# A change to a kernel

A Trainium2 kernel in Tile. Each change is traced through the code before it is run; then its result is given, and at the end why.

## The inputs

From the reference program:

~~~python
D_MODEL = 2048
BATCH = 1
SEQ = 256
DEPTH = 1
D_RNN = 2048
N_RNN_BLOCKS = 8
RNN_BLOCK = D_RNN // N_RNN_BLOCKS
CONV_WIDTH = 4
LRU_C = 8.0
N_Q_HEADS = 32
N_KV_HEADS = 4
HEAD_DIM = 64
Q_GROUP = N_Q_HEADS // N_KV_HEADS
WINDOW = 128
ATTN_BLOCK = 128
ROPE_THETA = 10000.0
D_FF = 4 * D_MODEL
RMS_EPS = 1e-6
NEG_INF = -1e30
IN_SPLITS = (D_RNN, D_RNN, N_Q_HEADS * HEAD_DIM, N_KV_HEADS * HEAD_DIM, N_KV_HEADS * HEAD_DIM, D_MODEL, D_MODEL)
IN_OFFSETS = tuple(int(o) for o in np.cumsum(IN_SPLITS)[:-1])
D_IN = int(sum(IN_SPLITS))
Q_CHUNK = 128
A_CONFIGS = ((128, 1), (512, 4), (2048, 16))
N_A_GROUPS = len(A_CONFIGS)
A_HEADS_PER_GROUP = 4
A_HEADS = N_A_GROUPS * A_HEADS_PER_GROUP
A_BLOCK = 128
B_HEADS = 8
MOBA_BLOCK = 256
MOBA_TOPK = 3
C_KV_HEADS = 3
C_GROUP = 4
C_HEADS = C_KV_HEADS * C_GROUP
CMP_STRIDE = 16
CMP_LEN = 2 * CMP_STRIDE
CMP_HIDDEN = 128
SLC_BLOCK = 64
SLC_TOPN = 16
WIN = 512
FORCE_SCORE = 1e9
N_HEADS = A_HEADS + B_HEADS + C_HEADS
def setup_inputs(seed=0):
    out = dict(first_inputs(seed))
    for name, value in second_inputs(seed + 1).items():
        if name != "x":
            out[name + "_2"] = value
    return out
def setup_inputs(seed=0):
    import zlib
    import numpy as np
    out = dict(_drawn_inputs(seed))
    spreads = {}
    factors = {'b_rg_a': 8.0,
     'b_rg_x': 8.0,
     'attn_sinks': 3.353,
     'norm_attn_2': 4.933,
     'conv_b_2': 6.184,
     'norm_mlp_2': 5.65}
    for name, (base, spread) in spreads.items():
        noise = np.random.default_rng([zlib.crc32(name.encode()), seed]).standard_normal(out[name].shape)
        drawn = base * np.exp(spread * noise) if base else spread * noise
        out[name] = __import__('jax').numpy.asarray(drawn.astype(out[name].dtype))
    for name, factor in factors.items():
        out[name] = (out[name] * factor).astype(out[name].dtype)
    return out
~~~

## The kernel

This version passes the check below. Parts that the changes do not touch are left out, as marked.

~~~python
import math
from contextlib import ExitStack
import numpy as np
import concourse.bass as bass
import concourse.tile as tile
from concourse import mybir
from concourse.masks import make_identity
from concourse._compat import with_exitstack
F32 = mybir.dt.float32
F32R = mybir.dt.float32r
I32 = mybir.dt.int32
AF = mybir.ActivationFunctionType
ALU = mybir.AluOpType
PSUM = bass.MemoryType.PSUM
D, S, P, DH = 2048, 256, 128, 64
EPS = 1e-6
NEG = -1e30
BIG = 3.0e38
A_W, B_W = 2304, 1536
C_BASE = A_W + B_W
FF2 = 5632
A_CONFIGS = ((128, 1), (512, 4), (2048, 16))
FF2_PARTS = (6, 6, 5, 5)
GELU_C = math.sqrt(2.0 / math.pi)
PAIRED = ([(o, k) for k in range(5) for o in range(2)] + [(0, 5), (0, 6), (0, 7), (1, 5), (1, 6), (1, 7)])
MADE_AT = (0, 1, 2, 3, 4, 6, 7, 8)
PC = {}
_n = 0
for _name, _w in (("g_mix_pre", 16), ("g_mix_post", 16), ("g_mlp_pre", 16), ("g_mlp_post", 16),
                  ("g_attn2", 16), ("g_mlp2", 16), ("g_final", 16), ("conv_w", 64), ("conv_b", 16),
                  ("b_rg_a", 16), ("b_rg_x", 16), ("lam", 16), ("conv2_w", 264), ("conv2_b", 88),
                  ("inv_freq", 1), ("sgn", 1)):
    PC[_name] = _n
    _n += _w
NPC = _n
def q_heads(j):
    return (j, 8 + j) if j < 8 else (8 + j, 16 + j)
def ar(a, n):
    return np.arange(a, a + n)
def head_cols(base, heads):
    return np.concatenate([ar(base + h * DH, DH) for h in heads])
def make_plan():
    plan = []
    def group(key, src, cols, kps):
        for kp in kps:
            plan.append((src, [key], 2 * kp, cols))
    def tall(name, src, kts):
        blocks = [((name, m), kt) for m in range(12, 16) for kt in kts]
        for i in range(0, len(blocks), 8):
            plan.append((src, blocks[i:i + 8], None, None))
    def paired(g0, g1, src, cols0, cols1):
        for o, kp in PAIRED:
            group((g0, g1)[o], src, (cols0, cols1)[o], (kp,))
    paired(("yr", 0), ("yr", 1), "w_in", ar(2048, 512), ar(2560, 512))
    for g in range(2, 4):
        group(("yr", g), "w_in", ar(2048 + 512 * g, 512), range(8))
    def around_gates(key, cols, n):
        for kp in range(8):
            group(key, "w_in", cols, (kp,))
            if n >= 0 and kp in (1, 4):
                k = n + (kp == 4)
                plan.append((("w_rg", k), [("rg", k)], 0, ar(0, 512)))
    for g in range(4):
        group(("xr", g), "w_in", ar(512 * g, 512), range(8))
        cols = np.concatenate([head_cols(4096, q_heads(j)) for j in range(4 * g, 4 * g + 4)])
        around_gates(("q", g), cols, 2 * g - 2)
    around_gates(("kv", 0), ar(6144, 512), 6)
    for g in range(4):
        group(("gr", g), "w_in", ar(6656 + 512 * g, 512), range(8))
        group(("pr", g), "w_rnn_proj", ar(512 * g, 512), range(8))
    for g in range(4):
        group(("ga", g), "w_in", ar(8704 + 512 * g, 512), range(8))
        group(("pa", g), "w_attn_proj", ar(512 * g, 512), range(8))
    for g in range(3):
        group(("wo", g), "w_out", ar(512 * g, 512), range(8))
    tall("wo", "w_out", range(16))
    for c in range(4):
        if c == 0:
            paired(("up", 0, 0), ("up", 0, 1), "w_mlp_up", ar(0, 512), ar(512, 512))
        for g in range(2 if c == 0 else 0, 4):
            group(("up", c, g), "w_mlp_up", ar(2048 * c + 512 * g, 512), range(8))
        for g in range(4 if c < 3 else 3):
            group(("dn", c, g), "w_mlp_down", ar(512 * g, 512), range(8 * c, 8 * c + 8))
    tall("dn", "w_mlp_down", range(48, 64))
    qc, kvc = C_BASE, C_BASE + 768
    def kv(i, h):
        return ar(kvc + i * 192 + h * DH, DH)
    c0 = np.concatenate([kv(0, 0), kv(0, 1), kv(0, 2), kv(1, 0), kv(1, 1), kv(1, 2), kv(2, 0), kv(4, 0)])
    c1 = np.concatenate([kv(2, 1), kv(4, 1), kv(2, 2), kv(4, 2), ar(qc, 256)])
    c2 = ar(qc + 256, 512)
    cv = np.concatenate([ar(kvc + 3 * 192, 192), ar(kvc + 5 * 192, 192), ar(kvc + 1152, 36)])
    paired(("c", 0), ("c", 1), "w_in_2", c0, c1)
    group(("c", 2), "w_in_2", c2, range(8))
    group(("cv", 0), "w_in_2", cv, range(8))
    for g in range(3):
        group(("a", g), "w_in_2", ar(768 * g, 512), range(8))
    av = np.concatenate([ar(768 * g + 512, 256) for g in range(3)])
    for g in range(2):
        group(("av", g), "w_in_2", av[384 * g:384 * g + 384], range(8))
    group(("b", 0), "w_in_2", ar(A_W, 512), range(8))
    group(("b", 1), "w_in_2", ar(A_W + 512, 512), range(8))
    group(("bv", 0), "w_in_2", ar(A_W + 1024, 512), range(8))
    for g in range(2):
        group(("wo2", g), "w_out_2", ar(512 * g, 512), (5, 6, 7, 0, 1, 2))
    for g in range(2):
        group(("wo2", g), "w_out_2", ar(512 * g, 512), (3, 4))
    for g in range(2, 4):
        group(("wo2", g), "w_out_2", ar(512 * g, 512), range(8))
    i0 = 0
    for c, n in enumerate(FF2_PARTS):
        for i in range(i0, i0 + n):
            group(("up2", i), "w_up_2", np.concatenate([ar(256 * i, 256), ar(FF2 + 256 * i, 256)]), range(8))
        e = i0 + n
        for g, kps in ((0, range(i0, e - 1)), (1, range(i0, e - 2)), (0, (e - 1,)), (1, (e - 2, e - 1)),
                       (2, range(i0, e)), (3, range(i0, e if c < 3 else i0))):
            group(("dn2", c, g), "w_down_2", ar(512 * g, 512), kps)
        i0 += n
    tall("dn2", "w_down_2", range(2 * (i0 - n), 2 * i0))
    return plan
PLAN = make_plan()
KIND = ["big" if c[3] is None or len(c[3]) == 512 else c[1][0][0] for c in PLAN]
NBIG = KIND.count("big")
SPLIT_AHEAD, RAW_BUFS = 4, 4
NHALF = 60
SLOT_NS = 2600.0
WARM = (9, 6, 6)
SIDE_NS = 500.0
BUDGET = 0.92
class Meter:
    def __init__(self, engine, fixed, rate):
        self.engine, self.fixed, self.rate, self.ns = engine, fixed, rate, 0.0
    def __getattr__(self, name):
        f = getattr(self.engine, name)
        def call(*args, **kw):
            out = kw.get("out", args[0] if args else None)
            n = 1
            for d in out.shape[1:]:
                n *= d
            self.ns += self.fixed + n * self.rate * (2 if name == "tensor_tensor_scan" else 1)
            return f(*args, **kw)
        return call
@with_exitstack
def two_block_kernel(ctx, tc, xT, pos, wbig, wcv, wav, par, sinks, tblT, onehot, tmask, mask1,
                     cmask, cw1, cw2, cpe, out):
    nc = tc.nc
    DVE, ACT, POOL, PE = nc.vector, nc.scalar, nc.gpsimd, nc.tensor
    DVE, ACT = Meter(DVE, 70.0, 1.05), Meter(ACT, 180.0, 0.84)
    const = ctx.enter_context(tc.tile_pool(name="const", bufs=1))
    ring = ctx.enter_context(tc.tile_pool(name="ring", bufs=1))
    halves = ctx.enter_context(tc.tile_pool(name="halves", bufs=NHALF))
    misc = ctx.enter_context(tc.tile_pool(name="misc", bufs=1))
    psum = ctx.enter_context(tc.tile_pool(name="psum", bufs=1, space=PSUM))
    dram = ctx.enter_context(tc.tile_pool(name="dram", bufs=1, space=bass.MemoryType.DRAM))
    ctx.enter_context(tc.manual_schedule())
    uid = [0]
    def nm(s):
        uid[0] += 1
        return f"{s}_{uid[0]}"
    def half(dt=F32, shape=(P, 2, S)):
        return halves.tile(list(shape), dt, tag="half", name=nm("half"))
    def mt(shape, tag, bufs=1, dt=F32):
        return misc.tile(shape, dt, tag=tag, bufs=bufs, name=nm(tag))
    def ps(tag, bufs):
        return psum.tile([P, 512], F32, tag=tag, bufs=bufs, name=nm(tag))
    def b2(ap):
        return ap[:, None, :].to_broadcast([P, 2, S])
    NS = len(PLAN)
    crit, pre, post, work = ([[] for _ in range(NS + 32)] for _ in range(4))
    first, last = {}, {}
    nmat = {}
    for i, (_, blocks, k0, _) in enumerate(PLAN):
        for bl in blocks:
            key = bl if k0 is not None else bl[0]
            first.setdefault(key, i)
            last[key] = i
            nmat[key] = nmat.get(key, 0) + (2 if k0 is not None else 1)
    tall_keys = {bl[0] for _, blocks, k0, _ in PLAN if k0 is None for bl in blocks}
    side, reuse, prev = {}, {}, None
    turns = ([], [])
    for _, blocks, k0, _ in PLAN:
        for bl in blocks:
            key = bl if k0 is not None else bl[0]
            if key not in side:
                side[key] = 1 - side[prev] if prev else 0
                turns[side[key]].extend([key] * (1 if key in tall_keys else 2))
            prev = key
    for turn in turns:
        for key, again in zip(turn, turn[2:] + [None] * 2):
            reuse.setdefault(key, first[again] if again else NS + 31)
    par_t = const.tile([P, NPC], F32, name="par_t")
    pos_i = half(I32, (P, S))
    snk = const.tile([P, 32], F32, name="snk")
    nsnk = const.tile([P, 32], F32, name="nsnk")
    msk1 = const.tile([P, S], F32, name="msk1")
    cmk = const.tile([P, 2, 2, 16], F32, name="cmk")
    ident = const.tile([P, P], F32, name="ident")
    identS = const.tile([P, P], F32, name="identS")
    ones = const.tile([P, 1], F32, name="ones")
    x3 = [mt([P, 3, S], "x3", 2) for _ in range(2)]
    CQ, SQ, CK = (x3[0][:, i, :] for i in range(3))
    SK, nz, rst = (x3[1][:, i, :] for i in range(3))
    hba = const.tile([P, 16], F32, name="hba")
    hbx = const.tile([P, 16], F32, name="hbx")
    c4 = const.tile([P, 16], F32, name="c4")
    nc4 = const.tile([P, 16], F32, name="nc4")
    halfpi = const.tile([P, 1], F32, name="halfpi")
    pads = [const.tile([P, 2, 260], F32, name=f"pad{i}") for i in range(2)]
    u_dram = dram.tile([32, 384], F32, name="u_dram")
    def col(name, i=0):
        c = PC[name] + i
        return par_t[:, c:c + 1]
    x_in = [half() for _ in range(8)]
    NG = PC["conv_w"]
    nc.scalar.dma_start(par_t[:, :NG], par[:, :NG])
    warm = const.tile([P, 1], F32, name="warm")
    DVE.memset(warm, 0.0)
    ACT.activation(warm, warm, AF.Copy)
    raws, highs, splits, srcs = {}, {}, {}, []
    cnt = {"big": 0, "cv": 0, "av": 0}
    for k, c in zip(KIND, PLAN):
        srcs.append((k, cnt[k], 512 if k == "big" else len(c[3])))
        cnt[k] += 1
    def halved(i):
        return (slice(0, 1), slice(1, 2)) if i == 0 else (slice(0, 2),)
    def issue_dma(i):
        if i >= NS:
            return
        k, n, w = srcs[i]
        t = ring.tile([P, 2, 512], F32, tag="raw", bufs=RAW_BUFS, name=nm("raw"))
        ap = {"big": wbig, "cv": wcv, "av": wav}[k][n]
        for a in halved(i):
            nc.sync.dma_start(t[:, a, :w], ap[:, a, :])
        raws[i] = t
    def issue_high(i):
        if i >= NS:
            return
        w = srcs[i][2]
        highs[i] = H = ring.tile([P, 2, 512], F32R, tag="wH", bufs=SPLIT_AHEAD + 1, name=nm("wH"))
        for a in halved(i):
            ACT.activation(H[:, a, :w], raws[i][:, a, :w], AF.Copy)
    def issue_low(i):
        if i >= NS:
            return
        w = srcs[i][2]
        t, H = raws.pop(i), highs.pop(i)
        L = ring.tile([P, 2, 512], F32R, tag="wL", bufs=SPLIT_AHEAD, name=nm("wL"))
        for a in halved(i):
            DVE.tensor_tensor(L[:, a, :w], t[:, a, :w], H[:, a, :w].bitcast(F32), op=ALU.subtract)
        splits[i] = (H, L)
        issue_dma(i + RAW_BUFS)
    for k in range(8):
        nc.sync.dma_start(x_in[k], xT[:, 2 * k:2 * k + 2, :])
        for i in range(2 * k, min(2 * k + 2, RAW_BUFS)):
            issue_dma(i)
    nhigh = nlow = 0
    POOL.memset(ones, 1.0)
    make_identity(nc, ident)
    DVE.tensor_scalar(identS, ident, 9.0 / 64.0, None, op0=ALU.mult)
    POOL.memset(halfpi, math.pi / 2)
    for t in pads:
        POOL.memset(t[:, :, 0:4], 0.0)
    def keep_warm(n):
        t = ps("sc", 2)
        for _ in range(n):
            PE.matmul(t[:, :P], ident, ident, start=True, stop=True)
    keep_warm(WARM[0])
    def split_act(src, H, L, scale=None):
        s = 1.0 if scale is None else scale
        ACT.activation(H, src, AF.Copy, scale=s)
        Hf = H.bitcast(F32)
        if scale is None:
            DVE.tensor_tensor(L, src, Hf, op=ALU.subtract)
        else:
            DVE.scalar_tensor_tensor(L, src, s, Hf, op0=ALU.mult, op1=ALU.subtract)
    class SumSq:
        def __init__(self):
            self.acc = None
            self.tail = []
        def add(self, src, tail=False):
            t = half(shape=src.shape)
            ACT.activation(t, src, AF.Square)
            if tail:
                self.tail.append(t)
            elif self.acc is None:
                self.acc = t
            elif len(src.shape) == 2:
                POOL.tensor_tensor(self.acc[:, 0, :], self.acc[:, 0, :], t, op=ALU.add)
            else:
                POOL.tensor_tensor(self.acc, self.acc, t, op=ALU.add)
        def fold(self):
            POOL.tensor_tensor(self.acc[:, 0, :], self.acc[:, 0, :], self.acc[:, 1, :], op=ALU.add)
        def stats(self):
            self.ps = ps("sc", 2)
            tiles = [self.acc[:, 0, :]] + self.tail
            for i, t in enumerate(tiles):
                for b in range(2):
                    PE.matmul(self.ps[:, b:b + 1], t[:, b * P:(b + 1) * P], ones, start=i == 0 and b == 0,
                              stop=i == len(tiles) - 1, skip_group_check=True)
        def rsqrt(self):
# ... lines 300 to 311 left out
        def bcast(self):
            self.pr = ps("sc", 2)
            for b in range(2):
                PE.matmul(self.pr[:, b * P:(b + 1) * P], self.y[:, b:b + 1].to_broadcast([P, P]), identS,
                          start=True, stop=True)
        def finish(self):
            self.R, self.rT = mt([P, S], "R", 2), mt([P, 2], "rT", 2)
            ACT.activation(self.R, self.pr[:, :S], AF.Copy)
            DVE.tensor_scalar(self.rT, self.y, 9.0 / 64.0, None, op0=ALU.mult)
    def norm_at(s, ss, after=None):
        pre[s].append(ss.fold)
        post[s].append(ss.stats)
        pre[s + 1].append(ss.rsqrt)
        post[s + 1].append(ss.bcast)
        pre[s + 2].insert(0, ss.finish)
        if after:
            pre[s + 2].insert(1, after)
    banks, rhs, done = {}, {}, {}
    moving = {"cv": 420, "av": 384, "bv": 512}
    def product(o, w, x, first_, last_):
        PE.matmul(o, w[0], x[0], start=first_, stop=False, skip_group_check=True)
        PE.matmul(o, w[0], x[1], start=False, stop=False, skip_group_check=True)
        PE.matmul(o, w[1], x[0], start=False, stop=last_, skip_group_check=True)
    def matmuls(i):
        _, blocks, k0, _ = PLAN[i]
        HL = splits.pop(i)
        for n, bl in enumerate(blocks if k0 is None else blocks * 2):
# ... lines 339 to 348 left out
            if k0 is None:
                w = [t.rearrange("p a b -> p (a b)")[:, n * P:(n + 1) * P] for t in HL]
                product(bk[0][:, :S], w, x, f, l)
                continue
            for m in range(0 if kind in moving else (2 if kind == "kv" else 4)):
                product(bk[m // 2][:, (m % 2) * S:(m % 2 + 1) * S], [t[:, n, m * P:(m + 1) * P] for t in HL], x,
                        f and m % 2 == 0, l)
            if kind == "kv" or kind in moving:
                for b in range(2):
                    if kind == "kv":
                        o, wc, st = bk[1][:, b * S:(b + 1) * S], slice(S, 512), f and b == 0
                    else:
                        o, wc, st = bk[b][:, :moving[kind]], slice(0, moving[kind]), f
                    product(o, [t[:, b * P:(b + 1) * P] for t in x], [t[:, n, wc] for t in HL], st, l)
    def on_evac(key, fn, at=None, need=NS + 31, table=None, rest=None):
        def run():
            for b, t in enumerate(banks.pop(key)):
                yield from fn(b, t)
            if rest:
                yield need
                for b in range(2):
                    yield from rest(b)
        s = last[key] + 1 if at is None else at
        if table:
            table[s].append(lambda: [None for _ in run()])
        else:
            work[s].append((min(need, reuse[key]), run))
    def on_work(s, need, run):
        work[s].append((need, run))
    queue = []
    def run_queue(due, until=0.0):
        queue.sort(key=lambda q: q[0])
        while queue and (queue[0][0] <= due or max(DVE.ns, ACT.ns) < until):
            need = next(queue[0][1], StopIteration)
            if need is StopIteration:
                queue.pop(0)
            elif need is not None:
                queue[0][0] = need
                queue.sort(key=lambda q: q[0])
    def view(t):
        return t.rearrange("p (a t) -> p a t", a=2)
# ... lines 390 to 392 left out
    def prod1(k):
        H, L = h1[k]
        for m in range(2):
            split_act(x_in[k][:, m, :], H[:, m, :], L[:, m, :], col("g_mix_pre", 2 * k + m))
        ss1.add(x_in[k])
    for k in range(8):
        crit[MADE_AT[k]].append(lambda k=k: prod1(k))
    def pick(lst):
        return lambda key, kt: (lst[kt // 2][0][:, kt % 2, :], lst[kt // 2][1][:, kt % 2, :])
    for kind in ("yr", "xr", "q", "kv", "gr", "ga"):
        rhs[kind] = pick(h1)
    def setup_pos():
# ... lines 405 to 471 left out
    def t5_build():
        oh = half(shape=(32, 384))
        tb = mt([32, 32], "t5b")
        mk = half(shape=(32, 384))
        nc.sync.dma_start(oh, onehot)
        nc.sync.dma_start(tb, tblT)
        nc.sync.dma_start(mk, tmask)
        return oh, tb, mk
    t5 = {}
    pre[10].append(lambda: t5.update(x=t5_build()))
    def t5_mm():
        oh, tb, mk = t5["x"]
        t5["ps"] = p = ps("sc", 2)
        PE.matmul(p[:32, :384], tb, oh, start=True, stop=True)
    def t5_out():
        oh, tb, mk = t5["x"]
        DVE.tensor_tensor(oh, t5["ps"][:32, :384], mk, op=ALU.add)
        POOL.dma_start(u_dram, oh)
    post[14].append(t5_mm)
    pre[15].append(t5_out)
    def bias_tile(h):
        t = half(shape=(P, S))
        nc.sync.dma_start(t, bass.AP(tensor=u_dram.tensor, offset=u_dram.offset + h * 384,
                                  ap=[[1, P], [1, S]]))
        return t
    gy = {}
    def load_small():
        nc.sync.dma_start(par_t[:, NG:], par[:, NG:])
        nc.sync.dma_start(pos_i, bass.AP(tensor=pos.tensor, offset=pos.offset, ap=[[0, P], [1, S]]))
        nc.sync.dma_start(snk, bass.AP(tensor=sinks.tensor, offset=sinks.offset, ap=[[0, P], [1, 32]]))
        nc.sync.dma_start(msk1, mask1)
        nc.sync.dma_start(cmk, cmask)
    pre[5].append(load_small)
    def gelu_steps(dst, t, tmp):
        ACT.activation(tmp, t, AF.Square)
        yield
        DVE.tensor_scalar(tmp, tmp, 0.044715, 1.0, op0=ALU.mult, op1=ALU.add)
        DVE.tensor_tensor(tmp, tmp, t, op=ALU.mult)
        yield
        ACT.activation(tmp, tmp, AF.Tanh, scale=GELU_C)
        yield
        DVE.scalar_tensor_tensor(dst, tmp, 1.0, t, op0=ALU.add, op1=ALU.mult)
        yield
    def gelu_into(dst, t, tmp):
        for _ in gelu_steps(dst, t, tmp):
            pass
    def ev_yr(g):
        def fn(b, t):
            gy[2 * g + b] = z = half()
            DVE.tensor_tensor(z, view(t), b2(ss1.R), op=ALU.mult)
            yield
        def rest(b):
            z = gy[2 * g + b]
            yield from gelu_steps(z, z, half())
        return fn, rest
    for g in range(4):
        fn, rest = ev_yr(g)
        on_evac(("yr", g), fn, need=first["xr", 1] + 4 * g, rest=rest)
    xf, xfs = {}, {}
    def ev_xr(g):
        def fn(b, t):
            DVE.tensor_tensor(pads[b][:, :, 4:260], view(t), b2(ss1.R), op=ALU.mult)
            yield
        def rest(b):
# ... lines 536 to 546 left out
            H, L = half(F32R), half(F32R)
# ... lines 548 to 551 left out
    for g in range(4):
        fn, rest = ev_xr(g)
        on_evac(("xr", g), fn, need=first["rg", 2 * g] - 1, rest=rest)
    rhs["rg"] = lambda key, kt: (xfs[key[1]][0][:, kt, :], xfs[key[1]][1][:, kt, :])
    yrnn = {}
    def ev_rg(n):
        st = {}
        def fn(b, t):
            th = half()
            bias = hbx if b else hba
            for m in range(2):
                f = 2 * n + m
                ACT.activation(th[:, m, :], view(t)[:, m, :], AF.Tanh, bias=bias[:, f:f + 1], scale=0.5)
                yield
            st[b] = th
            if b == 1:
                xfs.pop(n)
        def lru1():
            a, v = half(), half()
            for m in range(2):
# ... lines 572 to 574 left out
                ACT.activation(v[:, m, :], st[0][:, m, :], AF.Tanh, bias=nc4[:, f:f + 1], scale=nc4[:, f:f + 1])
                yield
            sq = st.pop(0)
            ACT.activation(sq, a, AF.Square)
            yield
            DVE.scalar_tensor_tensor(v, sq, 1.0, v, op0=ALU.add, op1=ALU.mult)
            yield
            POOL.tensor_tensor(a, a, b2(nz), op=ALU.mult)
            DVE.tensor_tensor(v, v, b2(rst), op=ALU.max)
            yield
            DVE.scalar_tensor_tensor(st[1], st[1], 1.0, xf.pop(n), op0=ALU.add, op1=ALU.mult)
            st["a"], st["v"] = a, v
            yield
        def lru2():
            a, v, ix = st["a"], st["v"], st[1]
            DVE.tensor_tensor(ix, v, ix, op=ALU.mult)
            yield
            for m in range(2):
                DVE.tensor_tensor_scan(v[:, m, :], a[:, m, :], ix[:, m, :], 0.0, op0=ALU.mult, op1=ALU.add)
                yield
            g = gy.pop(n)
            DVE.scalar_tensor_tensor(g, v, 0.5, g, op0=ALU.mult, op1=ALU.mult)
            yield
            H, L = half(F32R), half(F32R)
            split_act(g, H, L)
            yrnn[n] = (H, L)
            yield
        return fn, lru1, lru2, st
    lru = {}
    def lru_pair(n):
        for k in (n, n + 1):
            yield from lru[k][1]()
        for k in (n, n + 1):
            v = lru[k][3]["v"]
            ACT.activation(v, v, AF.Sqrt, scale=0.25)
        yield
        for k in (n, n + 1):
            yield from lru[k][2]()
    for n in range(8):
        lru[n] = ev_rg(n)
        on_evac(("rg", n), lru[n][0], need=last["rg", n] + 2)
        if n % 2:
            on_work(last["rg", n] + 2, min(last["rg", n] + 16, first["pr", 0] + n - 2), lambda n=n: lru_pair(n - 1))
    rhs["pr"] = lambda key, kt: (yrnn[kt // 2][0][:, kt % 2, :], yrnn[kt // 2][1][:, kt % 2, :])
    qT, kT, vA = {}, {}, {}
    def rope(dst, n, t, C, Sn):
        zs, t1 = half(), half()
        z = view(t)
        for q in range(4):
            a, b = 32 * q, 32 * (q ^ 1)
            ACT.activation(zs[a:a + 32], z[b:b + 32], AF.Copy)
            yield
        DVE.tensor_tensor(t1, z, b2(C), op=ALU.mult)
        yield
        DVE.tensor_tensor(zs, zs, b2(Sn), op=ALU.mult)
        yield
        POOL.tensor_tensor(t1, t1, zs, op=ALU.add)
        dst[n] = t1
    def ev_q(g):
        def fn(b, t):
            yield from rope(qT, 2 * g + b, t, CQ, SQ)
        return fn
    for g in range(4):
        on_evac(("q", g), ev_q(g))
    def ev_kv(b, t):
        if b == 0:
            yield from rope(kT, 0, t, CK, SK)
        else:
            vA[0] = v = half()
            for i in range(2):
                DVE.tensor_scalar(v[:, i, :], view(t)[:, i, :], ss1.rT[:, i:i + 1], None, op0=ALU.mult)
                yield
    on_evac(("kv", 0), ev_kv, need=last["kv", 0] + 2)
    def stack(t, o):
        r, n = slice(64 * o, 64 * o + 64), slice(64 - 64 * o, 128 - 64 * o)
        q = half(F32R)
        ACT.activation(q[r], t[r], AF.Copy)
        DVE.tensor_tensor(q[n], t[r], q[r].bitcast(F32), op=ALU.subtract)
        return q
    class Unit:
        def __init__(self, qk, v0, v1, base, T, sink=None, gate=None):
            self.qk, self.v, self.b = qk, (v0, v1), base
            self.T, self.sink, self.gate = T, sink, gate
        def scores(self):
            self.sc = ps("sc", 2)
            qk = self.qk()
            for b in range(2):
                for n, (q, k) in enumerate(qk):
                    PE.matmul(self.sc[:, b * S:(b + 1) * S], q[:, b * P:(b + 1) * P], k, start=n == 0,
                              stop=n == len(qk) - 1, skip_group_check=True)
        def exp(self):
            self.p = half(shape=(P, 388))
            nmx = mt([P, 2], "nmx", 8)
            self.den = mt([P, 2], "den", 8)
            T, p, o = self.T(), self.p, 1
            init = BIG
            if self.sink is not None:
                o = 0
                init = self.sink
                DVE.tensor_copy(p[:, 0:130:129], self.sink.to_broadcast([P, 2]))
            DVE.tensor_tensor_reduce(out=p[:, 1:129], in0=self.sc[:, 0:128], in1=T[:, 127::-1], scale=-1.0,
                                     scalar=init, op0=ALU.add, op1=ALU.min, accum_out=nmx[:, 0:1])
            DVE.tensor_tensor_reduce(out=p[:, 130:386], in0=self.sc[:, S:2 * S], in1=T[:, ::-1], scale=-1.0,
                                     scalar=init, op0=ALU.add, op1=ALU.min, accum_out=nmx[:, 1:2])
            ACT.activation(p[:, o:129], p[:, o:129], AF.Exp, bias=nmx[:, 0:1], scale=-1.0,
                           accum_out=self.den[:, 0:1])
            ACT.activation(p[:, 129 + o:386], p[:, 129 + o:386], AF.Exp, bias=nmx[:, 1:2], scale=-1.0,
                           accum_out=self.den[:, 1:2])
            self.nmx = nmx
        def scale(self, rc=None):
            if rc is None:
                rc = mt([P, 2], "rc", 4)
                DVE.reciprocal(rc, self.den)
                if self.gate is not None:
                    DVE.tensor_tensor(rc, rc, self.gate(), op=ALU.mult)
            p = self.p
            DVE.tensor_scalar(p[:, 1:129], p[:, 1:129], rc[:, 0:1], None, op0=ALU.mult)
            DVE.tensor_scalar(p[:, 130:386], p[:, 130:386], rc[:, 1:2], None, op0=ALU.mult)
        def tr(self):
            self.pt = ps("pt", 1)
            for i, c in enumerate((1, 130, 258)):
                PE.transpose(self.pt[:, i * P:(i + 1) * P], self.p[:, c:c + P], ident)
        def evpt(self):
            self.PT = half(shape=(P, 384))
            ACT.activation(self.PT, self.pt[:, :384], AF.Copy)
        def pv(self, ot, start=True, stop=True):
            r = slice(self.b, self.b + DH)
            v0, v1 = self.v
            PE.matmul(ot[r, 0:256], v0(), self.PT[:, 0:256], start=start, stop=False, skip_group_check=True)
            PE.matmul(ot[r, 128:256], v1(), self.PT[:, 256:384], start=False, stop=stop, skip_group_check=True)
    def duo(s, u0, u1, before=None, ot=None, start=True, stop=True, extra=None, done=None):
        box = ot if ot is not None else {}
        def pv():
            if start:
                box["ot"] = ps("ot", 1)
            for u in (u0, u1):
                u.pv(box["ot"], start, stop and extra is None)
            if extra:
                extra(box["ot"])
        if before:
            pre[s].append(before)
        post[s].append(u0.scores)
        pre[s + 1].append(u0.exp)
        post[s + 1].append(u1.scores)
        pre[s + 2] += [u1.exp, u0.scale]
        post[s + 2].append(u0.tr)
        pre[s + 3] += [u0.evpt, u1.scale]
        post[s + 3].append(u1.tr)
        pre[s + 4].append(u1.evpt)
        post[s + 4].append(pv)
        if done:
            pre[s + 5].append(lambda: done(box["ot"]))
    def store_split(dst, key, slot):
        def fn(ot):
            if key not in dst:
                dst[key] = (half(F32R), half(F32R))
            H, L = dst[key]
            split_act(ot[:, 0:S], H[:, slot, :], L[:, slot, :])
        return fn
    yatt = {}
    sa = first["gr", 0] + 12
    qs1, ks1 = {}, {}
    def pair(q, qm, ks, km, o):
        r = slice(64 * o, 64 * o + 64)
        q = q[:, qm, :]
        return (q, ks[o][:, km, :]), (q[r], ks["L"][r, km, :])
    def qk1(j, o):
        return pair(qs1[j // 2, o], j % 2, ks1, j // 8, o)
    def stack_q1(n):
        t = qT.pop(n)
        for o in range(2):
            qs1[n, o] = stack(t, o)
            yield
    def stack_k1():
        yield from stack_k(ks1, kT.pop(0))
    def stack_k(dst, t):
        L = dst["L"] = half(F32R)
        for o in range(2):
            r, n = slice(64 * o, 64 * o + 64), slice(64 - 64 * o, 128 - 64 * o)
            H = dst[o] = half(F32R)
            ACT.activation(H[r], t[r], AF.Copy)
            yield
            ACT.activation(H[n], t[r], AF.Copy)
            DVE.tensor_tensor(L[r], t[r], H[r].bitcast(F32), op=ALU.subtract)
            yield
    on_work(last["kv", 0] + 2, sa - 1, stack_k1)
    for n in range(8):
        on_work(sa + 8 * n - 8, sa + 8 * n - 1, lambda n=n: stack_q1(n))
    for j in range(16):
        hA, hB = q_heads(j)
        us = []
        for i, h in enumerate((hA, hB)):
            kvh = h // 8
            us.append(Unit(lambda j=j, i=i: qk1(j, i),
                           lambda kvh=kvh: vA[0][:, 0, kvh * DH:(kvh + 1) * DH],
                           lambda kvh=kvh: vA[0][:, 1, kvh * DH:(kvh + 1) * DH],
                           64 * i, lambda: msk1, sink=nsnk[:, h:h + 1]))
        duo(sa + 4 * j, us[0], us[1], done=store_split(yatt, j // 2, j % 2))
    rhs["pa"] = lambda key, kt: (yatt[kt // 2][0][:, kt % 2, :], yatt[kt // 2][1][:, kt % 2, :])
    sg, rr, mix = {}, {}, {}
    def ev_gate(g):
        def fn(b, t):
            z = half()
            DVE.tensor_tensor(z, view(t), b2(ss1.R), op=ALU.mult)
            yield
            ACT.activation(z, z, AF.Tanh, scale=0.5)
            sg[b] = z
            yield
        return fn
    def ev_pr(g):
        def fn(b, t):
            z = sg.pop(b)
            DVE.scalar_tensor_tensor(z, z, 1.0, view(t), op0=ALU.add, op1=ALU.mult)
            rr[2 * g + b] = z
            yield
        return fn
    def ev_pa(g):
        def fn(b, t):
            z = sg.pop(b)
            DVE.scalar_tensor_tensor(z, z, 1.0, view(t), op0=ALU.add, op1=ALU.mult)
            POOL.tensor_tensor(z, z, rr.pop(2 * g + b), op=ALU.add)
            yield
            H, L = half(F32R), half(F32R)
            split_act(z, H, L, 0.5)
            mix[2 * g + b] = (H, L)
            yield
        return fn
    for g in range(4):
        on_evac(("gr", g), ev_gate(g))
        on_evac(("pr", g), ev_pr(g))
        on_evac(("ga", g), ev_gate(g))
        on_evac(("pa", g), ev_pa(g), need=first["wo", 0] + 2 * g)
    rhs["wo"] = lambda key, kt: (mix[kt // 2][0][:, kt % 2, :], mix[kt // 2][1][:, kt % 2, :])
    xres = {}
    def load_x():
        for k in range(8):
            xres[k] = half()
            nc.sync.dma_start(xres[k], xT[:, 2 * k:2 * k + 2, :])
    pre[first["wo", 0] + 2].append(load_x)
    def scaled(ss, src, dst, gain, f, tail=False):
        ss.add(src, tail)
        if len(src.shape) == 2:
            src, dst = src[:, None, :], dst[:, None, :]
        for m in range(src.shape[1]):
            if tail:
                DVE.tensor_scalar(dst[:, m, :], src[:, m, :], col(gain, f + m), None, op0=ALU.mult)
            else:
                yield
                ACT.activation(dst[:, m, :], src[:, m, :], AF.Copy, scale=col(gain, f + m))
        yield
    def post_norm(ss, ys, resid, gnext, ssn, hn, s1):
        def crit_norm():
            ss.stats()
            keep_warm(WARM[1])
            ss.rsqrt()
            ss.bcast()
            keep_warm(WARM[2])
        crit[s1].append(crit_norm)
        def total(k, m=slice(0, 2)):
            y, r = ys[k], ss.pr[:, :S]
            DVE.tensor_tensor(y[:, m, :], y[:, m, :], b2(r) if k else r, op=ALU.mult)
            eng = DVE if k < 2 else POOL
            eng.tensor_tensor(resid[k][:, m, :], resid[k][:, m, :], y[:, m, :], op=ALU.add)
        def prod(k):
            H, L = hn[k] = half(F32R), half(F32R)
            for m in range(2):
                if k == 0:
                    total(k, m)
                split_act(resid[k][:, m, :], H[:, m, :], L[:, m, :], col(gnext, 2 * k + m))
            ys.pop(k)
            if k == 0:
                total(1)
            ssn.add(resid[k])
        for k in range(8):
            if k > 1:
                crit[s1 + MADE_AT[k - 1]].append(lambda k=k: total(k))
            crit[s1 + MADE_AT[k]].append(lambda k=k: prod(k))
    ywo = {}
    ssw = SumSq()
    def ev_wo(g):
        def fn(b, t):
            y = ywo[2 * g + b] = half()
            yield from scaled(ssw, view(t), y, "g_mix_post", 4 * g + 2 * b)
        return fn
    def ev_wo_t(m):
        def fn(b, t):
            if m % 2 == 0:
                ywo[m // 2] = half()
            yield from scaled(ssw, t[:, :S], ywo[m // 2][:, m % 2, :], "g_mix_post", m, m == 15)
            if m == 14:
                ssw.fold()
        return fn
    for g in range(3):
        on_evac(("wo", g), ev_wo(g))
    for m in range(12, 16):
        on_evac(("wo", m), ev_wo_t(m), table=crit if m == 15 else None, need=last["wo", m] + 2)
    ss2 = SumSq()
    h2 = {}
    s1 = first["up", 0, 0]
    post_norm(ssw, ywo, xres, "g_mlp_pre", ss2, h2, s1)
    norm_at(s1 + 11, ss2)
    rhs["up"] = lambda key, kt: (h2[kt // 2][0][:, kt % 2, :], h2[kt // 2][1][:, kt % 2, :])
    ub = {}
    def ev_up(c, g):
        def fn(b, t):
            z = half()
            DVE.scalar_tensor_tensor(z, view(t), 0.0, b2(ss2.R), op0=ALU.max, op1=ALU.mult)
            yield
            H, L = half(F32R), half(F32R)
            ACT.activation(H, z, AF.Square)
            DVE.tensor_tensor(z, z, z, op=ALU.mult)
            yield
            DVE.tensor_tensor(L, z, H.bitcast(F32), op=ALU.subtract)
            ub[c, 2 * g + b] = (H, L)
            yield
        return fn
    for c in range(4):
        for g in range(4):
            on_evac(("up", c, g), ev_up(c, g), need=first["dn", c, 0] + 2 * g - 1)
    rhs["dn"] = lambda key, kt: tuple(ub[kt // 16, kt % 16 // 2][i][:, kt % 2, :] for i in range(2))
    ymlp = {}
    ssm = SumSq()
    def ev_dn(c, g):
        def fn(b, t):
            n = 2 * g + b
            if c == 0:
                ymlp[n] = half()
                ACT.activation(ymlp[n], view(t), AF.Copy)
            else:
                DVE.tensor_tensor(ymlp[n], ymlp[n], view(t), op=ALU.add)
            if c == 3:
                yield from scaled(ssm, ymlp[n], ymlp[n], "g_mlp_post", 2 * n)
            yield
        return fn
    def ev_dn_t(m):
        def fn(b, t):
            y = ymlp[m // 2][:, m % 2, :]
            DVE.tensor_tensor(y, y, t[:, :S], op=ALU.add)
            yield from scaled(ssm, y, y, "g_mlp_post", m, m == 15)
            if m == 14:
                ssm.fold()
        return fn
    for c in range(4):
        for g in range(4 if c < 3 else 3):
            on_evac(("dn", c, g), ev_dn(c, g))
    for m in range(12, 16):
        on_evac(("dn", m), ev_dn_t(m), table=crit if m == 15 else None, need=last["dn", m] + 2)
    ss3 = SumSq()
    h3 = {}
    s2 = first["c", 0]
    post_norm(ssm, ymlp, xres, "g_attn2", ss3, h3, s2)
    RQ = const.tile([P, S], F32, name="RQ")
    rT3h = const.tile([P, 2], F32, name="rT3h")
    def after3():
        DVE.tensor_scalar(RQ, ss3.R, 0.125, None, op0=ALU.mult)
        DVE.tensor_scalar(rT3h, ss3.rT, 0.5, None, op0=ALU.mult)
    norm_at(s2 + 11, ss3, after3)
    for kind in ("c", "cv", "a", "av", "b", "bv"):
        rhs[kind] = lambda key, kt: (h3[kt // 2][0][:, kt % 2, :], h3[kt // 2][1][:, kt % 2, :])
    XC = [None, None]
    w1t = [None, None]
    w2t = {}
    def load_cmp():
        for i in range(2):
            XC[i] = mt([P, 3, S], "x3", 2)
            w1t[i] = [half(shape=(P, 4, P)) for _ in range(4)]
            for q in range(4):
                nc.sync.dma_start(w1t[i][q], cw1[i, :, 4 * q:4 * q + 4, :])
            POOL.memset(XC[i][:, 1:3, 240:256], 0.0)
            nc.sync.dma_start(XC[i][:, 0, 240:256], cpe[i])
        w2t[0] = mt([P, 2, DH], "w2k")
        w2t[1] = mt([P, DH], "w2v")
        for r in range(2):
            nc.sync.dma_start(w2t[0][:, r, :], cw2[0])
        nc.sync.dma_start(w2t[1], cw2[1])
    pre[s2 + 1].append(load_cmp)
    kC, qC, vC, gC = {}, {}, {}, {}
    def ev_x(i, h, z, base):
        DVE.tensor_tensor(XC[i][0:64, h, 0:240], z[base:base + 64, 0:240], ss3.R[0:64, 0:240], op=ALU.mult)
        DVE.tensor_tensor(XC[i][64:128, h, 0:240], z[base:base + 64, 16:256], ss3.R[64:128, 16:256], op=ALU.mult)
    def ev_sw(i, z):
        t = kC[i] = half()
        for br in range(2):
            for o in (0, 64):
                DVE.tensor_tensor(t[o:o + 64, br, :], z[64 * br:64 * br + 64, :], ss3.R[o:o + 64, :], op=ALU.mult)
                yield
    def ev_qs(dst, n, t, R):
        dst[n] = half()
        DVE.tensor_tensor(dst[n], view(t), b2(R), op=ALU.mult)
# ... lines 964 to 976 left out
    def ev_c1(b, t):
        if b == 0:
            yield from ev_sw(1, view(t)[:, 0, :])
            yield from ev_sw(2, view(t)[:, 1, :])
        else:
            yield ev_qs(qC, 0, t, RQ)
    def ev_c2(b, t):
        yield ev_qs(qC, 1 + b, t, RQ)
    def ev_cv(b, t):
        if b == 0:
            gC[0] = mt([P, 2, 36], "gC")
        vC[b] = half(shape=(P, 384))
        ACT.activation(vC[b], t[:, 0:384], AF.Copy, scale=ss3.rT[:, b:b + 1])
        ACT.activation(gC[0][:, b, :], t[:, 384:420], AF.Tanh, scale=rT3h[:, b:b + 1])
        if b == 1:
            DVE.tensor_scalar(gC[0], gC[0], 0.5, 0.5, op0=ALU.mult, op1=ALU.add)
        yield
# ... lines 994 to 998 left out
    def cmp_hidden(i):
        p = cmp["h", i] = ps("sc", 2)
        for l in range(16):
            PE.matmul(p[:, 0:48].rearrange("p (h n) -> p h n", h=3), w1t[i][l // 4][:, l % 4, :],
                      XC[i][:, :, l:l + 241:16], start=l == 0, stop=l == 15)
    def cmp_gelu(i):
        p = cmp.pop(("h", i))
        bias = mt([P, 1], "cb", 2)
        DVE.tensor_copy(bias, p[:, 15:16])
# ... lines 1008 to 1021 left out
    def cmp_kv_mm():
        p = cmp["kv"] = ps("sc", 2)
        PE.matmul(p[:, 0:48], w2t[0].rearrange("p a d -> p (a d)"), cmp["hk"].rearrange("p h n -> p (h n)"),
                  start=True, stop=True)
        for h in range(3):
            PE.matmul(p[:, 64 + 64 * h:128 + 64 * h], cmp["hv"][:, h].rearrange("p a n -> p (a n)"), w2t[1],
                      start=True, stop=True)
    def cmp_kv_ev():
        kc, vc = mt([P, 3, 2, 16], "kc"), mt([P, 3, DH], "vc")
        DVE.memset(kc, 0.0)
        k = cmp["kv"][:, 0:48].rearrange("p (h n) -> p h n", h=3)
        for o in range(2):
            DVE.tensor_copy(kc[64 * o:64 * o + 64, :, o, :], k[64 * o:64 * o + 64])
        DVE.tensor_copy(vc, cmp["kv"][:, 64:256].rearrange("p (h d) -> p h d", h=3))
        cmp["k"], cmp["v"] = kc, vc
    def cmp_scores():
        p = cmp["s"] = ps("sc", 2)
        for qb in range(2):
            for j in range(6):
                c = (qb * 6 + j) * 32
                PE.matmul(p[:, c:c + 32], qC[j // 2][:, j % 2, qb * P:(qb + 1) * P],
                          cmp["k"][:, j // 2].rearrange("p a n -> p (a n)"), start=True, stop=True)
# ... lines 1044 to 1072 left out
    def cmp_tr(kvh):
        p = cmp["t", kvh] = ps("sc", 2)
        for qb in range(2):
            PE.transpose(p[:, qb * P:(qb + 1) * P],
                         cmp["p"][qb][:, 4 * kvh:4 * kvh + 4, :].rearrange("p h n -> p (h n)"), ident)
    def cmp_tr_ev(kvh):
        t = half(shape=(P, S))
        ACT.activation(t, cmp.pop(("t", kvh))[:, :S], AF.Copy)
        cmp["pT", kvh] = t
    b = last["c", 0] + 3
# ... lines 1083 to 1096 left out
    def stack_c(n):
        t, q = kC.pop(n), qC.pop(n)
        H, L = ksC[n] = half(F32R), half(F32R)
        split_act(t, H, L)
        yield
        for o in range(2):
            qsC[n, o] = stack(q, o)
            yield
# ... lines 1105 to 1119 left out
            def fetch(bt=bt, i=i):
                for o in range(2):
                    bt[o] = bias_tile(20 + 2 * i + o)
            def extra(ot, i=i):
                for o in range(2):
                    h = 2 * i + o
                    r, kr = slice(64 * o, 64 * o + 64), slice(32 * (h % 4), 32 * (h % 4) + 32)
                    PE.matmul(ot[r, 0:S], cmp["v"][kr, h // 4, :], cmp["pT", h // 4][kr, :],
                              start=False, stop=True, skip_group_check=True,
                              tile_position=(32 * (h % 4), 64 * o))
# ... lines 1130 to 1135 left out
    def ev_a(g):
        def fn(b, t):
            yield ev_qs((qA, kA)[b], g, t, (RQ, ss3.R)[b])
        return fn
    def ev_av(g):
        def fn(b, t):
            vAm[b, g] = half(shape=(P, 384))
            ACT.activation(vAm[b, g], t[:, 0:384], AF.Copy, scale=ss3.rT[:, b:b + 1])
            yield
        return fn
# ... lines 1146 to 1150 left out
    def stack_qk(qs, ks, q, k, n):
        t = q.pop(n)
        for o in range(2):
            qs[n, o] = stack(t, o)
            yield
        ks[n] = {}
        yield from stack_k(ks[n], k.pop(n))
    def qkA(g, jp, o):
        return pair(qsA[g, o], jp, ksA[g], jp, o)
# ... lines 1160 to 1168 left out
        def fetch(o, g):
            bt[o, g] = bias_tile(4 * g + 2 * jp + o)
# ... lines 1171 to 1200 left out
            def pv(u0=u0, u1=u1, box=box):
                box["ot"] = ps("ot", 1)
                u0.pv(box["ot"])
                u1.pv(box["ot"])
# ... lines 1205 to 1217 left out
    def ev_b(i):
        def fn(b, t):
            yield ev_qs((qB, kB)[i], b, t, (RQ, ss3.R)[i])
        return fn
    def ev_bv(b, t):
        vB[b] = half(shape=(P, 512))
        ACT.activation(vB[b], t, AF.Copy, scale=ss3.rT[:, b:b + 1])
        yield
# ... lines 1226 to 1228 left out
    def qkB(i, o):
        return pair(qsB[i // 2, o], i % 2, ksB[i // 2], i % 2, o)
# ... lines 1231 to 1240 left out
        def fetch(bt=bt, i=i):
            for o in range(2):
                bt[o] = bias_tile(12 + 2 * i + o)
# ... lines 1244 to 1248 left out
    def ev_wo2(g):
        def fn(b, t):
            n = 2 * g + b
            DVE.tensor_tensor(xres[n], xres[n], view(t), op=ALU.add)
            yield
            H, L = half(F32R), half(F32R)
            for m in range(2):
                split_act(xres[n][:, m, :], H[:, m, :], L[:, m, :], col("g_mlp2", 2 * n + m))
                yield
            h4[n] = (H, L)
            ss4.add(xres[n])
            yield
        return fn
    for g in range(4):
        on_evac(("wo2", g), ev_wo2(g), need=first["up2", 0] + 2 * g - 1)
    s3 = first["up2", 0]
    norm_at(s3 + 7, ss4)
    rhs["up2"] = lambda key, kt: (h4[kt // 2][0][:, kt % 2, :], h4[kt // 2][1][:, kt % 2, :])
    f2 = {}
    def ev_up2(i):
        st = {}
        def fn(b, t):
            DVE.tensor_tensor(pads[b][:, :, 4:260], view(t), b2(ss4.R), op=ALU.mult)
            yield
        def rest(b):
# ... lines 1274 to 1284 left out
            if b == 1:
# ... lines 1286 to 1289 left out
                H, L = half(F32R), half(F32R)
# ... lines 1291 to 1294 left out
    for i in range(22):
        c = next(c for c in range(4) if i < sum(FF2_PARTS[:c + 1]))
        k = i - sum(FF2_PARTS[:c])
        need = last["dn2", c, 0] if k == FF2_PARTS[c] - 1 else first["dn2", c, 0] + k
        fn, rest = ev_up2(i)
        on_evac(("up2", i), fn, at=None if i else s3 + 9, rest=rest,
                need=min(need - 1, last["up2", min(i + 1, 21)] if i < 21 else NS))
    rhs["dn2"] = lambda key, kt: (f2[kt // 2][0][:, kt % 2, :], f2[kt // 2][1][:, kt % 2, :])
    ssf = SumSq()
    xg = {}
    def ev_dn2(c, g):
        def fn(b, t):
            n = 2 * g + b
            DVE.tensor_tensor(xres[n], xres[n], view(t), op=ALU.add)
            if c == 3:
                xg[n] = half()
                yield from scaled(ssf, xres[n], xg[n], "g_final", 2 * n)
            yield
        return fn
    def ev_dn2_t(m):
        def fn(b, t):
            x = xres[m // 2][:, m % 2, :]
            if m % 2 == 0:
                xg[m // 2] = half()
            DVE.tensor_tensor(x, x, t[:, :S], op=ALU.add)
            yield from scaled(ssf, x, xg[m // 2][:, m % 2, :], "g_final", m, m == 15)
            if m == 14:
                ssf.fold()
        return fn
# ... lines 1324 to 1328 left out
    def ahead(i):
        return min(SPLIT_AHEAD, i // 2)
# ... lines 1331 to 1363 left out
    for k in range(8):
        for m in (slice(0, 1), slice(1, 2)) if k == 0 else (slice(0, 2),):
            y = xg[k][:, m, :]
            DVE.tensor_tensor(y, y, ssf.pr[:, None, :S].to_broadcast(list(y.shape)), op=ALU.mult)
            (nc.sync if k % 2 else nc.scalar).dma_start(out[:, 2 * k + m.start:2 * k + m.stop, :], y)
def _bucket():
    n = np.arange(0, 256)
    nf = np.maximum(n, 1).astype(np.float32)
    large = 16 + (np.log(nf / np.float32(16)) / np.float32(math.log(2048 / 16)) * np.float32(16)).astype(np.int32)
    return np.where(n < 16, n, np.minimum(large, 31))
# ... lines 1374 to 1397 left out
def _feat(a):
    return np.asarray(a, np.float32).reshape(-1, 128).T
def _arrange(inp):
    A = {k: np.asarray(v) for k, v in inp.items()}
    rows = np.concatenate([head_cols(0, q_heads(j)) for j in range(16)])
    W = {
        "w_in": A["w_in"][0], "w_rnn_proj": A["w_rnn_proj"][0], "w_attn_proj": A["w_attn_proj"][0][rows],
        "w_out": A["w_out"][0], "w_mlp_up": A["w_mlp_up"][0], "w_mlp_down": A["w_mlp_down"][0],
        "w_in_2": A["w_in_2"][0], "w_out_2": A["w_out_2"][0], "w_up_2": A["w_up_2"][0],
# ... lines 1407 to 1413 left out
    cnt = {"big": 0, "cv": 0, "av": 0}
    for k, (src, blocks, k0, cols) in zip(KIND, PLAN):
        if k0 is None:
            for n, ((_, m), kt) in enumerate(blocks):
# ... lines 1418 to 1421 left out
        blk = W[src][k0 * 128:(k0 + 2) * 128]
        c0 = int(cols[0])
        if (np.diff(cols) == 1).all():
            blk = blk[:, c0:c0 + len(cols)]
        else:
            blk = blk[:, cols]
        {"big": wbig, "cv": wcv, "av": wav}[k][cnt[k]] = blk.reshape(2, 128, -1).transpose(1, 0, 2)
        cnt[k] += 1
    par = np.zeros((128, NPC), np.float32)
    def put(name, a):
        f = _feat(a)
        par[:, PC[name]:PC[name] + f.shape[1]] = f
# ... lines 1434 to 1448 left out
    par[:, PC["inv_freq"]] = np.tile(freq, 4)
    par[:, PC["sgn"]] = np.tile(np.repeat(np.array([-1.0, 1.0], np.float32), 32), 2)
# ... lines 1451 to 1463 left out
def kernel(**inputs):
# ... lines 1465 to 1468 left out
    for name, a in _arrange(inputs).items():
        arrays[f"in_{name}_dram"] = a
        args.append(nc.dram_tensor(f"in_{name}_dram", a.shape, mybir.dt.from_np(a.dtype), kind="ExternalInput").ap())
    args.append(nc.dram_tensor("out_0_dram", (128, 16, 256), F32, kind="ExternalOutput").ap())
# ... lines 1473 to 1478 left out
~~~

## The check

Each version is built for the chip and then run in the instruction-level simulator with its race detector on. The run must end, and the outputs must be finite and agree with the reference within bounds. A version can fail by a data race, a semaphore race, a deadlock, NaN or inf, wrong values, a read of memory that it has not written, or a refusal by the build. The simulator fills memory that was never written with NaN and refuses most reads of bytes that still belong to an earlier tile. Tile gives a tile its slot at its first write; tiles of one tag take their slots in the order in which the code first writes them, while other ready work may be reordered; a deadlock over slots is found when the kernel is built.

## Change 1, to the kernel above

~~~diff
--- before.py
+++ after.py
@@ -54,20 +54,22 @@
     paired(("yr", 0), ("yr", 1), "w_in", ar(2048, 512), ar(2560, 512))
     for g in range(2, 4):
         group(("yr", g), "w_in", ar(2048 + 512 * g, 512), range(8))
-    def around_gates(key, cols, n):
+    def around_gates(key, cols, n, at=(1, 4)):
         for kp in range(8):
             group(key, "w_in", cols, (kp,))
-            if n >= 0 and kp in (1, 4):
-                k = n + (kp == 4)
+            if n >= 0 and kp in at:
+                k = n + at.index(kp)
                 plan.append((("w_rg", k), [("rg", k)], 0, ar(0, 512)))
     for g in range(4):
         group(("xr", g), "w_in", ar(512 * g, 512), range(8))
         cols = np.concatenate([head_cols(4096, q_heads(j)) for j in range(4 * g, 4 * g + 4)])
         around_gates(("q", g), cols, 2 * g - 2)
-    around_gates(("kv", 0), ar(6144, 512), 6)
-    for g in range(4):
-        group(("gr", g), "w_in", ar(6656 + 512 * g, 512), range(8))
-        group(("pr", g), "w_rnn_proj", ar(512 * g, 512), range(8))
+    around_gates(("kv", 0), ar(6144, 512), 6, (3, 6))
+    for gs in ((0, 1), (2, 3)):
+        for g in gs:
+            group(("gr", g), "w_in", ar(6656 + 512 * g, 512), range(8))
+        for g in gs:
+            group(("pr", g), "w_rnn_proj", ar(512 * g, 512), range(8))
     for g in range(4):
         group(("ga", g), "w_in", ar(8704 + 512 * g, 512), range(8))
         group(("pa", g), "w_attn_proj", ar(512 * g, 512), range(8))
@@ -732,7 +734,7 @@
             split_act(ot[:, 0:S], H[:, slot, :], L[:, slot, :])
         return fn
     yatt = {}
-    sa = first["gr", 0] + 12
+    sa = first["gr", 0] + 8
     qs1, ks1 = {}, {}
     def pair(q, qm, ks, km, o):
         r = slice(64 * o, 64 * o + 64)
@@ -778,19 +780,19 @@
             DVE.tensor_tensor(z, view(t), b2(ss1.R), op=ALU.mult)
             yield
             ACT.activation(z, z, AF.Tanh, scale=0.5)
-            sg[b] = z
+            sg[2 * g + b] = z
             yield
         return fn
     def ev_pr(g):
         def fn(b, t):
-            z = sg.pop(b)
+            z = sg.pop(2 * g + b)
             DVE.scalar_tensor_tensor(z, z, 1.0, view(t), op0=ALU.add, op1=ALU.mult)
             rr[2 * g + b] = z
             yield
         return fn
     def ev_pa(g):
         def fn(b, t):
-            z = sg.pop(b)
+            z = sg.pop(2 * g + b)
             DVE.scalar_tensor_tensor(z, z, 1.0, view(t), op0=ALU.add, op1=ALU.mult)
             POOL.tensor_tensor(z, z, rr.pop(2 * g + b), op=ALU.add)
             yield
~~~

### Trace

1. The hunks in order.
- `around_gates` gains `at`; the gate blocks of `("kv", 0)` move from kp 1, 4 to kp 3, 6.
- The plan runs gr0, gr1, pr0, pr1, gr2, gr3, pr2, pr3. PLAN order, `first`, `last`, `side`, `reuse` and the weight packing follow.
- `sa` goes from `first["gr", 0] + 12` to `+ 8`, which moves `stack_k1`, `stack_q1` and all sixteen duos.
- `sg` is keyed by `2 * g + b` in `ev_gate`, `ev_pr` and `ev_pa`. These are tiles of tag "half", `NHALF = 60`.

2. Positions. yr takes chunks 0..31 (16 paired, 16 plain). The four xr/q rounds take 16, 18, 18, 18, so kv starts at 102. Its kp 0..3 are 102..105, rg6 is 106, kp 4..6 are 107..109, rg7 is 110 and kp 7 is 111. `at.index` gives 0 and 1, so k = 6, 7. Then gr0 is 112..119, gr1 120..127, pr0 128..135, pr1 136..143, gr2 144..151, gr3 152..159, pr2 160..167, pr3 168..175, ga0 176..183 and pa0 184..191. The packing loop walks the same PLAN, so weights stay aligned; totals and widths are unchanged.

3. Is xfs ready for the moved gates? `ev_xr(3)` has need `first["rg", 6] - 1` = 105, after xr3 ends at 91. rg6 reads at 106 and rg7 at 110. Ready.

4. Do the accumulation banks collide? rg6, rg7 and gr0 all follow kv, so they share the side opposite kv. rg6 is due at min(108, 110) = 108. rg7 has last 110, enters work[111] and is due at min(112, 112) = 112, where gr0 starts. kv enters at 112 and is due at min(113, first gr1 = 120) = 113. Later keys alternate: gr0 gives way to pr0 at 128, gr1 to pr1 at 136, gr2 to pr2 at 160, gr3 to pr3 at 168. Each deadline follows its own last product. The bank allocation lines inside `matmuls` are left out; the deadlines themselves are consistent.

5. Does lru_pair(6) find its data? It enters at 112 with need min(126, 128 + 7 - 2 = 133) = 126. The rg7 evacuation is due at 112, so it sorts first and fills `st[1]`. yrnn[6] and yrnn[7] are complete by 126, before pr0 reads them at 134 and 135. That holds.

6. Are the gate keys right? With the old key b, gr1 would overwrite gr0 before pr0. Now gr0 writes 0, 1 and gr1 writes 2, 3; pr0 pops 0, 1 and pr1 pops 2, 3. gr3 writes 6, 7 and pr3 pops them. ga g then writes the same keys and pa g pops them. Values are right.

7. Attention with sa = 120. stack_k1 enters at 113 with need 119, behind ev_kv due at 113, so kT[0] exists. stack_q1(0) is in 112..119 and q0 was evacuated long before. Duo 0 scores at 120. Duo 15 starts at 180 and finishes at 185; yatt[7] is read at 191. "sc", "pt" and "ot" keep their spacing within the duos. No missing data.

8. The half pool is the remaining question: do 60 slots suffice now that two gate groups are held early and attention is earlier? Count tiles live at slot 168, after its pre work and before pr3's first products:
- h1: eight (H, L) pairs, read later by ga, 16. Their creation is in left-out lines, but `prod1` unpacks them as H, L of width [:, m, :], and `post_norm` builds its like with `half(F32R), half(F32R)`.
- ks1: L, H[0], H[1], 3. vA[0]: 1. Sum 20.
- yrnn: eight pairs, 16. Every pr group reads all of them, and pr3 is the last reader, starting at 168. Sum 36.
- gates: gr0, gr1, gr2 and gr3, two each, 8. `ev_pr` works in place into `rr`, held until pa. gr3 must be evacuated by 168, as pr3 takes its banks. Sum 44.
- qT[7]: 1, since stack_q1(7) enters only at 168. qs1[6, 0..1]: 2, since stack_q1(6) has need 120 + 48 - 1 = 167. Sum 47.
- yatt[0..5]: `store_split` allocates pair 5 on j = 10's done, at 120 + 40 + 5 = 165. 12. Sum 59.
- duo j = 11 starts at 164: u0.evpt in pre[167], u1.evpt in pre[168], pv in post[168]. Two PT tiles, 2. Sum 61.

9. Does the count merely reflect a constant that the passing code also exceeds? Repeat it at 168 for the old version, sa = 124. h1, ks1, vA, yrnn are 36. Gates are 6, because old gr3 occupies 160..167 and enters work only at 168, with reuse at ga0, 176. yatt[0..4] is 10; qs1[5] is 2 (j = 11 scores at 168); qT[6], qT[7] are 2; j = 10's PT pair is 2. Sum 58, or 59 with stack_q1(6) done early, 60 while `stack` still reads its source. That exactly fits 60. When old gr3's two tiles arrive, pr3 is already releasing a yrnn pair each slot. The new order brings gr3's two tiles before any yrnn release, and the earlier `sa` adds yatt[5].

10. Can slot 61 be found? Releases next come from pr3's product at 168 (yrnn[0]) and from pv in post[168], both placed after these writes. p of u1 is already gone, read by tr in post[167]; qs1[5] ended at 165. A first write needing a slot whose last reader is placed later under `manual_schedule` cannot be given one if that reader has to wait for this write, or for work placed behind it on its engine. The main loop is left out; its usual reading is pre and due queue, then matmuls, then post. This rests on the names and on `norm_at`'s use of them. Earlier early evacuation of gr3 does not lower the count.

11. Weighing. Plan indexing, gate keys, bank deadlines and LRU timing hold. The one fault is slot exhaustion of tag "half" near slot 168, 61 against 60, found when the kernel is built as a deadlock over slots. Since it is found when the kernel is built, it precedes any data fault. The forecast is a deadlock, with the unseen loop order as the main doubt.

Verdict before the run: it deadlocks (chance of passing: 22 in 100).

### Result

The version deadlocked.

~~~text
DeadlockException: Deadlock detected!
Tile half_919_6402 (needed by I-6403, InstActivation from kernel.py::142) is waiting for a slot of tag 'half' of pool 'halves' (bufs=60); all of that tag's slots are held by half_17_141, half_18_142, half_19_143, half_20_144, half_21_145, half_22_146, half_23_147, half_24_148, half_25_149, half_26_150, half_27_151, half_28_152, half_29_153, half_30_154, half_31_155, half_32_156, half_359_2748, half_360_2749, half_372_2850, half_373_2851, half_451_3458, half_452_3459, half_459_3524, half_460_3525, half_506_3830, half_544_4149, half_550_4186, half_551_4187, half_552_4194, half_553_4195, half_570 [cut]
Tile pt_923_6437 (needed by I-6438, InstMatmult from kernel.py::698) is waiting for a slot of tag 'pt' of pool 'psum' (bufs=1); all of that tag's slots are held by pt_917_6396.
Tile raw_937_6499 (needed by I-6500, InstDMACopy from kernel.py::234) is waiting for a slot of tag 'raw' of pool 'ring' (bufs=4); all of that tag's slots are held by raw_906_6318, raw_915_6367, raw_922_6410, raw_927_6447.
If the tiles on a line above must be live at the same time, raise bufs= for their tag or give some of them another tag.
  line 1475, in kernel: with tile.TileContext(nc) as tc:
~~~

## Trying a fix

Steps 8 and 10 find it. Tag half, bufs=60, refuses half_919_6402; the holder list is cut. Numbering between pt_917 and pt_923 suggests u0.evpt, likely near slot 163. gr3's two early tiles are the excess; idle pads can hold them until pa3.

~~~diff
--- before.py
+++ after.py
@@ -775,7 +775,7 @@
     rhs["pa"] = lambda key, kt: (yatt[kt // 2][0][:, kt % 2, :], yatt[kt // 2][1][:, kt % 2, :])
     sg, rr, mix = {}, {}, {}
-    def ev_gate(g):
-        def fn(b, t):
-            z = half()
+    def ev_gate(g, own=False):
+        def fn(b, t):
+            z = pads[b][:, :, 4:260] if own else half()
             DVE.tensor_tensor(z, view(t), b2(ss1.R), op=ALU.mult)
             yield
@@ -803,5 +803,5 @@
         return fn
     for g in range(4):
-        on_evac(("gr", g), ev_gate(g))
+        on_evac(("gr", g), ev_gate(g, g == 3))
         on_evac(("pr", g), ev_pr(g))
         on_evac(("ga", g), ev_gate(g))
~~~

Only gr3 uses the pads, after xr3's convolution and long before up2; columns 0:4 stay zero and ga3 keeps its own half tiles. No space is added. With qs1[5], qs1[6], yatt[5] and one p live, slot 165 counts exactly 60. A late stack_q1(6) there can await u1.scores, and pr3 frees yrnn from 168. The remaining risk is an uncounted tile in left-out lines. Chance of passing: 77 in 100.

The patched version passed the check.

The run confirms that keeping gr3's two gate tiles out of tag "half" cures the shortage in the build and the simulator; the patched version was not run on a chip. It does not confirm the slot estimate or the count of exactly 60, which rest partly on left-out lines. The patch gives up no part of the change: the gate order and `sa` stay. It ties both pads to gr3 until pa3.

## Why change 1 failed

Tag "half" has `NHALF = 60` slots, and a tile's first write must wait for a free one. That rule comes from the section on the check, and the message shows the wait. The decisive fact is the order of release: `yrnn` keeps its sixteen tiles until pr3's products begin at 168, and the new plan holds gr3's two tiles before that.

Before the change gr3 was evacuated only from slot 168, the slot at which pr3 begins to release `yrnn` pairs, and `sa` at `+ 12` put `yatt[5]` at 169. That protected these lines.

The shortage need not wait for step 8's slot. At 163, with gr3 and `stack_q1(6)` done early, h1 16, ks1 3, vA 1, yrnn 16, gates 8, yatt 10, qs1 4, qT[7] 1 and u1's `p` 1 hold 60, so u0's `PT` is the 61st. At 167 the count is 61 again. The exact slot is not pinned.

On a chip. The build stops while the instructions are being ordered, so no program exists and nothing reaches a chip.

The trace in hindsight. The forecast was right. Step 8 decided it, by counting "half" tiles to 61 against 60 from gates, yrnn and the extra yatt pair. Its slot 168 is likely late. Step 8 looked only at the point where both `PT` tiles are live; one slot earlier, at 167, u1's `p` stands in for the second `PT`. The doubt in step 10 about the left-out main loop is settled as to the outcome: a slot cannot be found. Step 4 left the bank allocation to unseen lines; the patched version passed with the same deadlines.

To carry over. When a change moves producers ahead of the group that releases a large set of tiles, or starts attention earlier, recount every live tile of the shared tag at each slot before that release. Include the short-lived `p` and `PT` tiles and work that may run early.
